# Reworked layer-0 modulation: column-tiled matmuls on a zero-padded conditioning operand, with the setup loads and the first-norm schedule reordered

A Trainium2 kernel in Tile, reviewed for correctness before it was run.

## The reference

~~~python
import math
import jax, jax.numpy as jnp
from jax import lax
import numpy as np
D_MODEL = 1024
BATCH = 1
SEQ = 128
DEPTH = 2
DEC_BATCH = 1
DEC_SEQ = 1024
PAST_LEN = 128
GRID_W = 64
BRANCH_W = 512
N_BRANCH = 3
SSM_P = 16
SSM_G = BRANCH_W // SSM_P
SSM_N = 64
N_DIR = 2
FOURIER_GROUPS = 4
FOURIER_C = BRANCH_W // FOURIER_GROUPS
HEAD_DIM = 64
N_HEADS = BRANCH_W // HEAD_DIM
N_KV = 2
KV_GROUP = N_HEADS // N_KV
KV_W = N_KV * HEAD_DIM
Q_BLOCK = 128
ROPE_THETA = 10000.0
EPS = 1e-6
DT_MIN = 1e-3
DT_MAX = 1e-1
SPLITS = (BRANCH_W, 2 * BRANCH_W, 3 * BRANCH_W, 4 * BRANCH_W, 5 * BRANCH_W,
          5 * BRANCH_W + KV_W, 5 * BRANCH_W + 2 * KV_W)
IN_WIDTH = 6 * BRANCH_W + 2 * KV_W
kernel_name = 'hybrid_s5_fnet_gqa_diffusion_step'
def rmsnorm(x, g):
    x32 = x.astype(jnp.float32)
    y = x32 * lax.rsqrt(jnp.mean(x32 * x32, axis=-1, keepdims=True) + EPS)
    return (y * g.astype(jnp.float32)).astype(x.dtype)
def adaln(cvec, w, b):
    m = jax.nn.silu(cvec) @ w + b
    shift, scale, gate = jnp.split(m[:, None, :], 3, axis=-1)
    return shift, scale, gate
def axial_rope(seq):
    rows = seq // GRID_W
    row = jnp.repeat(jnp.arange(rows), GRID_W).astype(jnp.float32)
    col = jnp.tile(jnp.arange(GRID_W), rows).astype(jnp.float32)
    n_freq = HEAD_DIM // 4
    inv = ROPE_THETA ** (-jnp.arange(n_freq, dtype=jnp.float32) / n_freq)
    ang = jnp.concatenate([row[:, None] * inv, col[:, None] * inv], axis=-1)
    return jnp.cos(ang), jnp.sin(ang)
def apply_rope(x, cos, sin):
    x32 = x.astype(jnp.float32)
    x1, x2 = x32[..., 0::2], x32[..., 1::2]
    c, s = cos[None, :, None, :], sin[None, :, None, :]
    out = jnp.stack([x1 * c - x2 * s, x1 * s + x2 * c], axis=-1)
    return out.reshape(x.shape).astype(x.dtype)
def blocked_attention(q, k, v):
    b, s = q.shape[0], q.shape[1]
    nblk = s // Q_BLOCK
    qb = q.reshape(b, nblk, Q_BLOCK, N_KV, KV_GROUP, HEAD_DIM).transpose(1, 0, 2, 3, 4, 5)
    scale = HEAD_DIM ** -0.5
    def one_block(qi):
        sc = jnp.einsum('bqkgd,bskd->bkgqs', qi, k).astype(jnp.float32) * scale
        p = jax.nn.softmax(sc, axis=-1).astype(v.dtype)
        return jnp.einsum('bkgqs,bskd->bqkgd', p, v)
    o = lax.map(one_block, qb)
    return o.transpose(1, 0, 2, 3, 4, 5).reshape(b, s, N_HEADS * HEAD_DIM)
def s5_discretise(a_re, a_im, log_dt, b_re, b_im):
    lam = lax.complex(a_re.astype(jnp.float32), a_im.astype(jnp.float32))
    dt = jnp.exp(log_dt.astype(jnp.float32))[:, None]
    a_bar = jnp.exp(lam * dt)
    b_mat = lax.complex(b_re.astype(jnp.float32), b_im.astype(jnp.float32))
    b_bar = ((a_bar - 1.0) / lam)[..., None] * b_mat
    return a_bar, b_bar
def s5_scan(u32, a_bar, b_bar, h0, reverse):
    bu = jnp.einsum('bsgp,gnp->bsgn', u32.astype(jnp.complex64), b_bar)
    if h0 is not None:
        first = -1 if reverse else 0
        bu = bu.at[:, first].add(a_bar * h0)
    a = jnp.broadcast_to(a_bar, bu.shape)
    def combine(e1, e2):
        a1, b1 = e1
        a2, b2 = e2
        return a1 * a2, a2 * b1 + b2
    _, hs = lax.associative_scan(combine, (a, bu), axis=1, reverse=reverse)
    return hs
def s5_mixer(u, a_re, a_im, log_dt, b_re, b_im, c_re, c_im, d_skip, h0_f, h0_b):
    b, s, _ = u.shape
    u32 = u.astype(jnp.float32).reshape(b, s, SSM_G, SSM_P)
    y = d_skip.astype(jnp.float32).reshape(SSM_G, SSM_P) * u32
    finals = []
    for d, (h0, rev) in enumerate(((h0_f, False), (h0_b, True))):
        a_bar, b_bar = s5_discretise(a_re[d], a_im[d], log_dt[d], b_re[d], b_im[d])
        hs = s5_scan(u32, a_bar, b_bar, h0, rev)
        c_mat = lax.complex(c_re[d].astype(jnp.float32), c_im[d].astype(jnp.float32))
        y = y + jnp.real(jnp.einsum('bsgn,gpn->bsgp', hs, c_mat))
        finals.append(hs[:, 0] if rev else hs[:, -1])
    return y.reshape(b, s, BRANCH_W).astype(u.dtype), finals
def fourier_mix(u):
    b, s, _ = u.shape
    u32 = u.astype(jnp.float32).reshape(b, s, FOURIER_GROUPS, FOURIER_C)
    z = jnp.real(jnp.fft.fft2(u32, axes=(1, 3), norm='ortho'))
    return z.reshape(b, s, BRANCH_W).astype(u.dtype)
def mixer_layer(x, cvec, lw, ctx_kv, ssm_h0, rope):
    (norm_g, ada_w, ada_b, w_in, a_re, a_im, log_dt, b_re, b_im, c_re, c_im, d_skip,
     glu_w, fnet_w, q_gain, k_gain, w_branch, merge_w, merge_b, w_out) = lw
    b, s, _ = x.shape
    shift, scale, gate = adaln(cvec, ada_w, ada_b)
    h = rmsnorm(x, norm_g) * (1.0 + scale) + shift
    a_in, a_gate, f_in, f_gate, q, k, v, c_gate = jnp.split(h @ w_in, SPLITS, axis=-1)
    h0_f, h0_b = (None, None) if ssm_h0 is None else ssm_h0
    ya, finals = s5_mixer(a_in, a_re, a_im, log_dt, b_re, b_im, c_re, c_im, d_skip, h0_f, h0_b)
    za = jax.nn.gelu(ya) @ glu_w
    ya = za[..., :BRANCH_W] * jax.nn.sigmoid(za[..., BRANCH_W:])
    yf = fourier_mix(f_in) @ fnet_w
    q = rmsnorm(q.reshape(b, s, N_HEADS, HEAD_DIM), q_gain)
    k = rmsnorm(k.reshape(b, s, N_KV, HEAD_DIM), k_gain)
    v = v.reshape(b, s, N_KV, HEAD_DIM)
    if rope is None:
        yc = blocked_attention(q, k, v)
    else:
        cos, sin = rope
        k_all = jnp.concatenate([apply_rope(k, cos, sin), ctx_kv[0]], axis=1)
        v_all = jnp.concatenate([v, ctx_kv[1]], axis=1)
        yc = blocked_attention(apply_rope(q, cos, sin), k_all, v_all)
    branches = jnp.stack([ya * jax.nn.silu(a_gate), yf * jax.nn.silu(f_gate),
                          yc * jax.nn.silu(c_gate)], axis=2)
    proj = jnp.einsum('bsnw,nwd->bsnd', branches, w_branch)
    g = jax.nn.sigmoid(h @ merge_w + merge_b).reshape(b, s, N_BRANCH, D_MODEL)
    merged = jnp.sum(g * proj, axis=2)
    return x + gate * (merged @ w_out), k, v, finals
def setup_inputs(seed: int = 0) -> dict:
    key = jax.random.key(seed)
    ks = jax.random.split(key, 32)
    f32 = jnp.float32
    def nrm(k, shape, scale):
        return jax.random.normal(k, shape, f32) * scale
    a_im = (math.pi * jnp.arange(SSM_N, dtype=f32))[None, None, None, :] + nrm(ks[12], (DEPTH, N_DIR, SSM_G, SSM_N), 0.01)
    return {
        'x_prompt': nrm(ks[0], (BATCH, SEQ, D_MODEL), 1.0),
        'x_sample': nrm(ks[1], (DEC_BATCH, DEC_SEQ, D_MODEL), 1.0),
        'cache_k': nrm(ks[2], (DEC_BATCH, DEPTH, PAST_LEN, N_KV, HEAD_DIM), 1.0),
        'cache_v': nrm(ks[3], (DEC_BATCH, DEPTH, PAST_LEN, N_KV, HEAD_DIM), 1.0),
        'state_ssm': nrm(ks[4], (DEC_BATCH, DEPTH, N_DIR, SSM_G, SSM_N, 2), 0.1),
        'c': nrm(ks[5], (DEC_BATCH, D_MODEL), 1.0),
        'c_ctx': nrm(ks[6], (D_MODEL,), 1.0),
        'norm_g': 1.0 + nrm(ks[7], (DEPTH, D_MODEL), 0.02),
        'ada_w': nrm(ks[8], (DEPTH, D_MODEL, 3 * D_MODEL), D_MODEL ** -0.5),
        'ada_b': nrm(ks[9], (DEPTH, 3 * D_MODEL), 0.02),
        'w_in': nrm(ks[10], (DEPTH, D_MODEL, IN_WIDTH), D_MODEL ** -0.5),
        'ssm_a_re': -0.5 + nrm(ks[11], (DEPTH, N_DIR, SSM_G, SSM_N), 0.01),
        'ssm_a_im': a_im,
        'ssm_log_dt': jax.random.uniform(ks[13], (DEPTH, N_DIR, SSM_G), f32, math.log(DT_MIN), math.log(DT_MAX)),
        'ssm_b_re': nrm(ks[14], (DEPTH, N_DIR, SSM_G, SSM_N, SSM_P), (2 * SSM_P) ** -0.5),
        'ssm_b_im': nrm(ks[15], (DEPTH, N_DIR, SSM_G, SSM_N, SSM_P), (2 * SSM_P) ** -0.5),
        'ssm_c_re': nrm(ks[16], (DEPTH, N_DIR, SSM_G, SSM_P, SSM_N), SSM_N ** -0.5),
        'ssm_c_im': nrm(ks[17], (DEPTH, N_DIR, SSM_G, SSM_P, SSM_N), SSM_N ** -0.5),
        'ssm_d': nrm(ks[18], (DEPTH, BRANCH_W), 1.0),
        'glu_w': nrm(ks[19], (DEPTH, BRANCH_W, 2 * BRANCH_W), BRANCH_W ** -0.5),
        'fnet_w': nrm(ks[20], (DEPTH, BRANCH_W, BRANCH_W), BRANCH_W ** -0.5),
        'q_gain': 1.0 + nrm(ks[21], (DEPTH, HEAD_DIM), 0.02),
        'k_gain': 1.0 + nrm(ks[22], (DEPTH, HEAD_DIM), 0.02),
        'w_branch': nrm(ks[23], (DEPTH, N_BRANCH, BRANCH_W, D_MODEL), BRANCH_W ** -0.5),
        'merge_w': nrm(ks[24], (DEPTH, D_MODEL, N_BRANCH * D_MODEL), D_MODEL ** -0.5),
        'merge_b': nrm(ks[25], (DEPTH, N_BRANCH * D_MODEL), 0.02),
        'w_out': nrm(ks[26], (DEPTH, D_MODEL, D_MODEL), D_MODEL ** -0.5),
        'final_g': 1.0 + nrm(ks[27], (D_MODEL,), 0.02),
    }
def reference(x_prompt, x_sample, cache_k, cache_v, state_ssm, c, c_ctx,
              norm_g, ada_w, ada_b, w_in, ssm_a_re, ssm_a_im, ssm_log_dt,
              ssm_b_re, ssm_b_im, ssm_c_re, ssm_c_im, ssm_d, glu_w, fnet_w,
              q_gain, k_gain, w_branch, merge_w, merge_b, w_out, final_g):
    rope = axial_rope(x_sample.shape[1])
    xp, xs = x_prompt, x_sample
    new_k, new_v, new_s = [], [], []
    for l in range(DEPTH):
        lw = (norm_g[l], ada_w[l], ada_b[l], w_in[l], ssm_a_re[l], ssm_a_im[l], ssm_log_dt[l],
              ssm_b_re[l], ssm_b_im[l], ssm_c_re[l], ssm_c_im[l], ssm_d[l], glu_w[l], fnet_w[l],
              q_gain[l], k_gain[l], w_branch[l], merge_w[l], merge_b[l], w_out[l])
        xp, k_l, v_l, fin = mixer_layer(xp, c_ctx[None, :], lw, None, None, None)
        new_k.append(k_l)
        new_v.append(v_l)
        new_s.append(jnp.stack([jnp.stack([jnp.real(hf), jnp.imag(hf)], axis=-1) for hf in fin], axis=1))
        st = state_ssm[:, l].astype(jnp.float32)
        h0 = lax.complex(st[..., 0], st[..., 1])
        xs, _, _, _ = mixer_layer(xs, c, lw, (cache_k[:, l], cache_v[:, l]), (h0[:, 0], h0[:, 1]), rope)
    y_prompt = rmsnorm(xp, final_g)
    y_sample = rmsnorm(xs, final_g)
    new_cache_k = jnp.stack(new_k, axis=1)
    new_cache_v = jnp.stack(new_v, axis=1)
    new_state_ssm = jnp.stack(new_s, axis=1)
    return (y_prompt, y_sample, new_cache_k, new_cache_v, new_state_ssm)
_drawn_inputs = setup_inputs
def setup_inputs(seed=0):
    import zlib
    import numpy as np
    out = dict(_drawn_inputs(seed))
    spreads = {}
    factors = {'cache_k': 8.0,
     'cache_v': 7.47,
     'state_ssm': 4.549,
     'norm_g': 3.037,
     'ssm_a_re': 4.04,
     'q_gain': 8.0,
     'k_gain': 3.278,
     'merge_b': 8.0,
     'final_g': 3.083}
    for name, (base, spread) in spreads.items():
        noise = np.random.default_rng([zlib.crc32(name.encode()), seed]).standard_normal(out[name].shape)
        drawn = base * np.exp(spread * noise) if base else spread * noise
        out[name] = __import__('jax').numpy.asarray(drawn.astype(out[name].dtype))
    for name, factor in factors.items():
        out[name] = (out[name] * factor).astype(out[name].dtype)
    return out
~~~

## The kernel before

This version passed the check below.

Parts that the change does not touch are left out, as marked.

~~~python
import math
from contextlib import ExitStack, contextmanager
import numpy as np
import concourse.bass as bass
import concourse.tile as tile
from concourse import mybir
F = mybir.dt.float32
R = mybir.dt.float32r
AF = mybir.ActivationFunctionType
OP = mybir.AluOpType
AX = mybir.AxisListType
PSUM = bass.MemoryType.PSUM
DRAM = bass.MemoryType.DRAM
D = 1024
DEPTH = 2
SP = 128
SL = 1024
NT = SP + SL
BW = 512
KD = D // 128
HD = 64
NH = 8
NG = 32
SP_P = 16
NSTATE = 64
EPS = 1e-6
TS = [(0, 384), (384, 384), (768, 384)]
C_AIN, C_AG, C_FIN, C_FG, C_Q, C_KV, C_CG = 0, 512, 1024, 1536, 2048, 2560, 2816
TWO_PI = 2.0 * math.pi
MAGIC = 12582912.0
# ... lines 31 to 35 left out
def shape_constants():
    k = {}
    k["ident"] = np.eye(128, dtype=np.float32)
    m = np.arange(128)
    ang = 2 * np.pi * ((m[:, None] * m[None, :]) % 128) / 128
# ... lines 41 to 48 left out
    odd = np.concatenate([8 * c + 1, 8 * c + 3])
    sc = 1.0 / math.sqrt(1024 * 128)
    tb = []
    for f in (np.cos, np.sin):
        t = np.stack([f(2 * np.pi * ((src[:, None] * out[None, :]) % 1024) / 1024) * sc for out in (even, odd)])
        if f is np.sin:
            t[1, 192] = np.sin(np.pi * odd / 2) * sc
        tb += _split12(t.astype(np.float32))
    k["dft_l"] = np.ascontiguousarray(np.stack(tb).reshape(4, 4, 128, 256).transpose(0, 2, 1, 3))
    pos = np.concatenate([8 * c + 1, 8 * c + 2, 8 * c + 3, 8 * np.arange(65), 8 * c2 + 4])
    out = np.concatenate([8 * c + 1, 8 * c + 2, 8 * c + 3, 8 * c2, 8 * c2 + 4])
    k["alt"] = np.concatenate([np.where(pos % 2 == 0, sc, -sc), np.round(np.cos(np.pi * out / 2)) * sc]).astype(np.float32)[None]
    row = np.repeat(np.arange(SL // 64), 64).astype(np.float32)
    col = np.tile(np.arange(64), SL // 64).astype(np.float32)
    inv = (np.float32(10000.0) ** (-np.arange(16, dtype=np.float32) / np.float32(16))).astype(np.float32)
    a = np.concatenate([row[:, None] * inv, col[:, None] * inv], -1).astype(np.float32)
    co = np.repeat(np.cos(a), 2, axis=1).astype(np.float32)
    si = np.repeat(np.sin(a), 2, axis=1).astype(np.float32)
    si[:, 0::2] *= -1
    t = (8 * c[:, None] + np.arange(8)[None, :])
# ... lines 69 to 73 left out
    k["sel"] = np.tile(np.eye(2, dtype=np.float32), (2, 1))
    return k
PACE = (1, 1)
HELD = 2
NA = 1
QT = 20
def drive(*gens):
    live = [[0.0, g, float(t)] for g, t in gens]
    while live:
        e = min(live, key=lambda x: x[0])
        try:
            e[0] += (next(e[1]) or 1.0) / e[2]
        except StopIteration:
            live.remove(e)
class Program:
    def __init__(self, ctx, tc, I, O, dbg=None):
        self.ctx, self.tc, self.nc, self.I, self.O, self.dbg = ctx, tc, tc.nc, I, O, dbg or {}
        self.perm = ctx.enter_context(tc.tile_pool(name="perm", bufs=1))
        self.ps = ctx.enter_context(tc.tile_pool(name="ps", bufs=1, space=PSUM))
        self.dp = ctx.enter_context(tc.tile_pool(name="dr", bufs=1, space=DRAM))
        self.hh, self.hl = {}, {}
    def sb(self, tag, shape, dtype=F, bufs=1, pool=None):
        return (pool or self.perm).tile(shape, dtype, name=tag, tag=tag, bufs=bufs)
# ... lines 97 to 102 left out
    def pst(self, tag, shape=(128, 512), dtype=F):
        return self.ps.tile(list(shape), dtype, name=tag, tag=tag, bufs={"pd": 2, "pt": 2, "pv": 1, "pa": 1}[tag])
    def dma(self, out, in_):
        if in_.dtype == R:
            out, in_ = out.bitcast(F), in_.bitcast(F)
        return self.nc.sync.dma_start(out, in_)
    def debug(self, name, ap, sl=None):
        if name in self.dbg:
            o = self.dbg[name]
            self.dma(o if sl is None else o[sl], ap)
    def act(self, out, in_, func=AF.Copy, bias=None, scale=None, accum=None):
        kw = {}
# ... lines 115 to 121 left out
    def tt(self, out, a, b, op, e=None):
        return (e or self.nc.vector).tensor_tensor(out=out, in0=a, in1=b, op=op)
    def stt(self, out, a, s, b, op0, op1, e=None, accum=None):
        kw = {} if accum is None else {"accum_out": accum}
        return (e or self.nc.vector).scalar_tensor_tensor(out, a, s, b, op0=op0, op1=op1, **kw)
    def sub_pool(self, out, a, hi):
        return self.tt(out, a, hi.bitcast(F), OP.subtract, e=self.nc.gpsimd)
    def split_sb(self, hi, lo, src):
        self.act(hi, src)
        self.sub_pool(lo, src, hi)
    def split_ps(self, hi, lo, src):
        self.act(hi, src)
        self.tt(lo, src, hi.bitcast(F), OP.subtract)
    def mm3(self, out, w, x, first, last):
        self.mm(out, w[0], x[0], first, False)
        self.mm(out, w[0], x[1], False, False)
        self.mm(out, w[1], x[0], False, last)
    def mm(self, out, w, x, first=True, last=True, **kw):
        return self.nc.tensor.matmul(out, w, x, start=first, stop=last, **kw)
    def tr(self, out, in_, ident=None):
        i = self.ident if ident is None else ident
        n = in_.shape[0]
        return self.nc.tensor.transpose(out, in_, i[:n, :n])
    def setup(self):
        nc, I = self.nc, self.I
        self.ident = self.sb("ident", [128, 128])
        self.dma(self.ident, I["ident"])
        self.load_x(0, 3)
        pdma = nc.gpsimd.dma_start
        self.ones = self.sb("ones", [128, 1])
        nc.vector.memset(self.ones, 1.0)
        self.fold = self.sb("fold", [128, 32])
        for i in range(4):
            nc.vector.tensor_copy(self.fold[32 * i:32 * i + 32], self.ident[32 * i:32 * i + 32, 32 * i:32 * i + 32])
        self.half9 = self.sb("half", [128, 9])
        nc.gpsimd.memset(self.half9, -0.5)
        self.half = self.half9[:, :8]
        vecs = [("c", I["c"][0], 8), ("c_ctx", I["c_ctx"], 8), ("norm_g", I["norm_g"], 16), ("ada_b", I["ada_b"], 48),
                ("merge_b", I["merge_b"], 48)]
        st = self.sb("fvst", [128, 128], pool=self.xp)
        off = 0
        self.fv = {}
        col = self.sb("fv", [128, 128])
        for nm, ap, k in vecs:
            pdma(st[off:off + k], ap.rearrange("l (k p) -> (l k) p" if len(ap.shape) == 2 else "(k p) -> k p", p=128))
            n = k // DEPTH
            for l in range(1 if len(ap.shape) == 1 else DEPTH):
                self.fv[nm, l] = col[:, off + n * l:off + n * l + (n if len(ap.shape) == 2 else k)]
            off += k
        ps = self.pst("pv")
        self.tr(ps[:, :off], st[:off])
        self.act(col[:, :off], ps[:, :off])
        self.mods = {}
        self.silc = self.sb("silc", [128, KD, 2])
        sc = self.silc
        self.act(sc[:, :, 0], self.fv["c_ctx", 0], AF.Silu)
        self.act(sc[:, :, 1], self.fv["c", 0], AF.Silu)
        self.hmb = []
        for l in range(DEPTH):
            t = self.sb(f"hmb{l}", [128, 24])
            nc.vector.tensor_scalar(t, self.fv["merge_b", l], 0.5, None, op0=OP.mult)
            self.hmb.append(t)
        self.dmask = self.sb("dmask", [128, 16])
        pdma(self.dmask, I["dmask"])
        self.identr = self.sb("identr", [128, 128], R)
        pdma(self.identr, I["ident"])
        self.xT_d = [self.dp.tile([D, NT], F, name=f"xTd{l}") for l in range(DEPTH)]
    def vec_cols(self, v):
        st = self.sb("fgst", [8, 128], pool=self.xp)
        self.dma(st, v.rearrange("(k p) -> k p", p=128))
        ps = self.pst("pv")
        self.tr(ps[:, :8], st)
        col = self.sb("fg", [128, 8], pool=self.xp)
        self.act(col, ps[:, :8])
        return col
    def wload(self, ap):
        nk = ap.shape[0] // 128
        st = self.sb("wst", [128, 4, 128], bufs=4)
        self.dma(st[:, :nk], ap.rearrange("(k p) n -> p k n", p=128))
        return st, nk
    def wsplit(self, st, nk):
        hi = self.sb("whi", [128, 4, 128], R, bufs=3)
        lo = self.sb("wlo", [128, 4, 128], R, bufs=3)
        self.act(hi[:, :nk], st[:, :nk])
        self.tt(lo[:, :nk], st[:, :nk], hi[:, :nk].bitcast(F), OP.subtract, e=self.nc.gpsimd)
        return hi, lo
    def dense_start(self):
        self.blocks, self.units, self.uload, self.usplit, self.upos = [], [], {}, {}, 0
        self.nl = self.nsplit = 0
    def dense_add(self, blocks):
        for b in blocks:
            b["u"] = []
            for ap in b["w"]:
                b["u"].append(len(self.units))
                self.units.append(ap)
            self.blocks.append(b)
    def dense_ahead(self, u, la=3, sa=1):
        while self.nl < min(len(self.units), u + la + 1):
            self.uload[self.nl] = self.wload(self.units[self.nl])
            self.nl += 1
        while self.nsplit < min(len(self.units), u + sa + 1):
            self.usplit[self.nsplit] = self.wsplit(*self.uload.pop(self.nsplit))
            self.nsplit += 1
    def dense(self, n):
        for _ in range(n):
            b = self.blocks.pop(0)
            u0 = b["u"][0]
            nk = b["nk"]
# ... lines 230 to 232 left out
            for j in js:
                w = TS[j][1]
                ps = self.pst("pd")
                for k in range(nk):
                    u = u0 + k // 4
                    if k % 4 == 0:
                        self.dense_ahead(u)
                    hi, lo = self.usplit[u]
                    self.mm3(ps[:, :w], (hi[:, k % 4], lo[:, k % 4]), b["rhs"](k, j), k == 0, k == nk - 1)
                    if k % 4 == 3 and k < nk - 1:
                        yield 4 * 3 * 163
                b["evac"](j, ps[:, :w])
                if j == js[-1]:
                    for u in b["u"]:
                        self.usplit.pop(u)
                yield 4 * 3 * 163
    def ada_alloc(self, l):
        if l not in self.mods:
            mod = self.sb(f"mod{l}", [128, 24, 2])
            A = self.sb(f"modA{l}", [128, 8, 2])
            self.mods[l] = dict(mod=mod, A=A, B=mod[:, 0:8], G=mod[:, 16:24])
    def ada_load(self, l, pool, bufs, o, k):
        st = self.sb("aw", [128, 2, 512], bufs=bufs, pool=pool)
        self.dma(st, self.I["ada_w"][l, 256 * k:256 * k + 256, 512 * o:512 * o + 512].rearrange("(a p) n -> p a n", p=128))
        return st
    def ada_first_gen(self, l, pool):
        self.ada_alloc(l)
        mod, A = self.mods[l]["mod"], self.mods[l]["A"]
        units = [2 * q + 8 * p for q in range(4) for p in (1, 0)]
        ld = []
        def load(m):
            st = self.sb("aw", [128, KD, 256], bufs=4, pool=pool)
            for h in range(2):
                self.dma(st[:, 4 * h:4 * h + 4], self.I["ada_w"][l, 512 * h:512 * h + 512, 128 * m:128 * m + 256].rearrange("(k p) n -> p k n", p=128))
            ld.append(st)
        for i in range(4):
            load(units[i])
            self.load_x(3 + i, 4 + i if i < 3 else 9)
        pa = self.ps.tile([128, 3, 512], F, name="pa", tag="pa", bufs=1)
        for i, m in enumerate(units):
            ps = pa[:, i % 3, 0:4].rearrange("p (m c) -> p m c", c=2)
            for b in range(2):
                for k in range(KD):
                    self.mm(ps[:, b], ld[i][:, k, 128 * b:128 * b + 128], self.silc[:, k], k == 0, k == KD - 1)
            if i < 4:
                load(units[i + 4])
            s = slice(m, m + 2)
            self.tt(mod[:, s], ps, self.fv["ada_b", l][:, s][:, :, None].to_broadcast([128, 2, 2]), OP.add)
            if m >= 8:
                g = slice(m - 8, m - 6)
                self.stt(A[:, g], mod[:, s], 1.0, self.fv["norm_g", l][:, g][:, :, None].to_broadcast([128, 2, 2]), OP.add, OP.mult)
            yield i
    def ada_out(self, l, o, pc):
        mod, A = self.mods[l]["mod"], self.mods[l]["A"]
        s = slice(4 * o, 4 * o + 4)
        pcv = pc[:, :8].rearrange("p (m c) -> p m c", c=2)
        self.tt(mod[:, s], pcv, self.fv["ada_b", l][:, s][:, :, None].to_broadcast([128, 4, 2]), OP.add)
        if o in (2, 3):
            g = slice(4 * (o - 2), 4 * (o - 2) + 4)
            self.stt(A[:, g], mod[:, s], 1.0, self.fv["norm_g", l][:, g][:, :, None].to_broadcast([128, 4, 2]), OP.add, OP.mult)
    def ada_side_gen(self, l, pool, parts, bufs=3):
        self.ada_alloc(l)
        units = [(o, k) for o in parts for k in range(4)]
        ld = {}
        for i, (o, k) in enumerate(units):
            while len(ld) < min(bufs - 1, len(units) - i):
                u = i + len(ld)
                ld[u] = self.ada_load(l, pool, bufs, *units[u])
            st = ld.pop(i)
            if k == 0:
                acc = self.sb("aacc", [128, 2, 512], bufs=2, pool=pool)
            for h in range(2):
                for c in range(2):
                    w = self.silc[:, 2 * k + h, c:c + 1]
                    if k == 0 and h == 0:
                        self.nc.vector.tensor_scalar(acc[:, c], st[:, h], w, None, op0=OP.mult)
                    else:
                        self.stt(acc[:, c], st[:, h], w, acc[:, c], OP.mult, OP.add)
            yield 1000
            if k == 3:
                at = self.sb("aT", [128, 2, 4, 4, 32], pool=pool)
                self.nc.vector.transpose(at.rearrange("p c m q r -> p (c m q r)"), acc.rearrange("p c n -> p (c n)"))
                ar = self.sb("aR", [128, 2, 4, 4], pool=pool)
                self.nc.vector.tensor_reduce(ar.rearrange("p c m q -> p (c m q)"), at.rearrange("p c m q r -> p (c m q) r"),
                                             axis=AX.X, op=OP.add)
                pc = self.pst("pt")
                for q in range(4):
                    self.mm(pc[32 * q:32 * q + 32, :8].rearrange("p (m c) -> p c m", c=2), self.fold, ar[:, :, :, q],
                            tile_position=(0, 32 * q))
                self.ada_out(l, o, pc)
    def load_x(self, t0, t1):
        I = self.I
        if t0 == 0:
            self.xt3 = [self.sb(f"hl{j}", [128, KD, 384]).rearrange("p k n -> p (k n)").rearrange("p (t d) -> p t d", t=3) for j in range(3)]
            self.xtok = [self.xt3[t // 3][:, t % 3] for t in range(9)]
        for t in range(t0, t1):
            src = (I["x_prompt"][0] if t == 0 else I["x_sample"][0]).rearrange("(c s) d -> s c d", s=8)
            self.dma(self.xtok[t], src if t == 0 else src[t - 1])
    def x_gen(self, xT, ssq):
        scr = self.sb("hh2", [128, KD, 384]).rearrange("p k n -> p (k n)")
        for t in range(9):
            xt = self.xtok[t]
            o = D * (t % 3)
            self.act(scr[:, o:o + 768], xt[:, :768], AF.Square, accum=ssq[:, 0, t:t + 1])
            self.stt(scr[:, o + 768:o + D], xt[:, 768:], 1.0, xt[:, 768:], OP.mult, OP.mult, accum=ssq[:, 1, t:t + 1])
            for h in range(2):
                ps = self.pst("pt")
                for k in range(4):
                    kk = 4 * h + k
                    self.tr(ps[:, 128 * k:128 * k + 128], xt[:, 128 * kk:128 * kk + 128])
                dst = xT[:, 4 * h:4 * h + 4, 128 * t:128 * t + 128]
                src = ps.rearrange("p (k n) -> p k n", k=4)
                if h == 0:
                    self.act(dst, src)
                else:
                    self.nc.vector.tensor_copy(dst, src)
                yield 4 * 109
    def ssq_alloc(self):
        return [self.sb(f"ssq{j}", [128, 384], pool=self.np_) for j in range(3)]
    def ssq_add(self, acc, j, k, x):
        if k == 0:
            self.act(acc[j], x, AF.Square)
        else:
            sq = self.sb("sq", [128, 384], bufs=2, pool=self.np_)
            self.act(sq, x, AF.Square)
            self.tt(acc[j], acc[j], sq, OP.add)
    def rstd_cols(self, ssq, n):
        ms = self.sb("ms", [128, 9], bufs=2)
        self.nc.vector.tensor_scalar(ms[:, :n], ssq, 1.0 / D, EPS, op0=OP.mult, op1=OP.add)
        r = self.sb("rs", [128, 9], bufs=2)
        self.tt(r[:, :n], ms[:, :n], self.half9[:, :n], OP.pow, e=self.nc.gpsimd)
        return r
    def rstd_rows(self, r, bufs=2):
        pb = self.pst("pt")
        for i in range(3):
            self.tr(pb[:, 128 * i:128 * i + 128], r[:, i:i + 1].to_broadcast([128, 128]))
        rb = self.sb("rb", [128, 384], bufs=bufs, pool=self.np_)
        self.act(rb, pb[:, :384])
        return rb
    def rstd_of(self, acc, j):
        ps = self.pst("pv")
        for i in range(3):
            self.mm(ps[:, i:i + 1], acc[j][:, 128 * i:128 * i + 128], self.ones)
        return self.rstd_cols(ps[:, :3], 3)
    def h_tiles(self, js=(0, 1, 2)):
        for j in js:
            self.hh[j] = self.sb(f"hh{j}", [128, KD, 384], R)
            self.hl[j] = self.sb(f"hl{j}", [128, KD, 384], R)
    def h_unit(self, l, j, k, x, rb, tmp):
        A, B = self.mods[l]["A"], self.mods[l]["B"]
        for (o, w, c) in (((0, 128, 0), (128, 256, 1)) if j == 0 else ((0, 384, 1),)):
            q = slice(o, o + w)
            if rb is None:
                self.nc.vector.tensor_scalar(tmp[:, q], x[:, q], A[:, k, c:c + 1], None, op0=OP.mult)
            else:
                self.stt(tmp[:, q], x[:, q], A[:, k, c:c + 1], rb[:, q], OP.mult, OP.mult)
            self.act(self.hh[j][:, k, q], tmp[:, q], AF.Identity, bias=B[:, k, c:c + 1])
            self.stt(self.hl[j][:, k, q], tmp[:, q], B[:, k, c:c + 1], self.hh[j][:, k, q].bitcast(F), OP.add, OP.subtract)
    def xr_tile(self):
        return self.sb("xr", [128, 384], bufs=3, pool=self.np_)
    def h_gen(self, l, xT, acc, js):
        for j in js:
            self.h_tiles((j,))
            r = self.rstd_of(acc, j)
            yield 4000
            rb = self.rstd_rows(r)
            for k in range(KD):
                self.h_unit(l, j, k, xT[:, k, 384 * j:384 * j + 384], rb, self.xr_tile())
                yield 900
    def rb_first(self, ssq, j):
        c = slice(3 * j, 3 * j + 3)
        self.tt(ssq[:, 0, c], ssq[:, 0, c], ssq[:, 1, c], OP.add)
        self.rb[j] = self.rstd_rows(self.rstd_cols(ssq[:, 0, c], 3), 3)
    def xr_first(self, xT, k):
        self.tt(self.xr0[:, k], xT[:, k, 0:384], self.rb[0], OP.mult)
    def h_first(self, xT, j, k):
        if j == 0:
            self.h_unit(0, j, k, self.xr0[:, k], None, self.xr_tile())
        else:
            self.h_unit(0, j, k, xT[:, k, 384 * j:384 * j + 384], self.rb[j], self.xr_tile())
    def rhs_h(self, k, j):
        return self.hh[j][:, k], self.hl[j][:, k]
    def colblk(self, w, c0, b, nk=8):
        return [w[512 * u:512 * u + 512, c0 + 128 * b:c0 + 128 * b + 128] for u in range(nk // 4)]
    def dma_rows(self, d, b, j, t, store):
        r = slice(128 * b, 128 * b + 128)
        if not isinstance(d, tuple):
            parts = [(d[r, 384 * j:384 * j + 384], t)]
        elif j == 0:
            parts = [(d[0][r], t[:, 0:128]), (d[1][r, 0:256], t[:, 128:384])]
        else:
            parts = [(d[1][r, 384 * j - 128:384 * j + 256], t)]
        for m, v in parts:
            self.dma(*((m, v) if store else (v, m)))
    def store_blocks(self, w, c0, nb, dst, func, rhs=None, nk=8):
# ... lines 428 to 435 left out
    def ssm_setup_gen(self, l):
        nc, I, P = self.nc, self.I, self.gp
        V = nc.vector
        S = {}
        def small(n, shape=(128, 32), tmp=True):
            return self.sb("sst_" + n if tmp else "ss_" + n, list(shape), pool=P if tmp else self.ep if n == "EB" else self.sp)
        lam = {}
# ... lines 443 to 560 left out
    def u_load(self, a_d, o):
        U = self.sb("ssU", [128, 8, 145], bufs=2, pool=self.gp)
# ... lines 563 to 574 left out
    def state_gen(self, l, a_d):
# ... lines 576 to 581 left out
        for i in range(8):
# ... lines 583 to 590 left out
            BA = self.sb("ss_BA", [128, 2, 4, 128], bufs=1, pool=self.gp)
# ... lines 592 to 597 left out
            U = Us[i // 2]
            for q in range(4):
                g = g0 + q
                ps = self.pst("pv") if q % 2 else self.ps.tile([128, 3, 512], F, name="pa", tag="pa", bufs=1)[:, 0]
# ... lines 602 to 610 left out
    def scan_gen(self, l):
        S, H = self.S, self.H
        for k in range(128):
            n = 2 if k < 16 else 1
            if n == 2:
                cur, nxt = H[:, :, :, k:k + 18:17], H[:, :, :, k + 1:k + 19:17]
                AR = S["AR"][:, :, :, None].to_broadcast([128, 2, 32, 2])
                AI = S["AI"][:, :, :, None].to_broadcast([128, 2, 32, 2])
            else:
                cur, nxt = H[:, :, :, k + 17:k + 18], H[:, :, :, k + 18:k + 19]
                AR, AI = S["AR"][:, :, :, None], S["AI"][:, :, :, None]
# ... lines 622 to 629 left out
    def finals(self, l):
        H = self.H
# ... lines 632 to 639 left out
    def ssm_out_gen(self, l, a_d, y_d):
        nc, S, H = self.nc, self.S, self.H
        tp_d = self.dp.tile([8, 128, 8, 128], F, name=f"tpd{l}")
        Er, Ei = S["EC"][:, 0], S["EC"][:, 1]
        Cr, Cn = S["Cre"], S["Cim"]
        CK = self.sb("ss_CK", [128, 2, 4, 15, 16], pool=self.gp)
# ... lines 646 to 649 left out
        U = {}
        def coef(i):
            g0 = 4 * i
            CA = self.sb("ss_CA", [128, 2, 4, 16, 8], bufs=3, pool=self.gp)
# ... lines 654 to 662 left out
        def toeplitz(i):
# ... lines 664 to 671 left out
            KV = self.sb("ss_KV", [128, 240], bufs=2, pool=self.gp)
# ... lines 673 to 678 left out
            T = self.sb("ss_TP", [128, 4, 16, 8], bufs=2, pool=self.gp)
# ... lines 680 to 682 left out
        for x in range(10):
# ... lines 684 to 694 left out
            if i % 2 == 0:
                Y = self.sb("ss_Y", [128, 8, 145], bufs=1, pool=self.gp)
            for q in range(4):
                g = g0 + q
                if q % 2 == 0:
                    pp = self.pst("pv") if q else self.ps.tile([128, 3, 512], F, name="pa", tag="pa", bufs=1)[:, 0]
# ... lines 701 to 715 left out
    def qkv_tables(self, l):
# ... lines 717 to 721 left out
        CG = self.sb("qk_CG", [128, 2, 8, 64], pool=P)
        SG = self.sb("qk_SG", [128, 2, 8, 64], pool=P)
# ... lines 724 to 732 left out
    def qkv_gen(self, l, qs_d, k_d, v_d, halves):
# ... lines 734 to 736 left out
        for half in halves:
            W = [[self.sb(f"qkW{u}{p}", [128, 4, 384], R, pool=P) for p in range(2)] for u in range(2)]
            def load(half, i):
                st = self.sb("jt", [128, 384], bufs=3)
                c0 = C_Q + 384 * (1 - half)
# ... lines 742 to 769 left out
            def post2(t, ps, rs):
# ... lines 771 to 805 left out
                def tail():
                    pa = self.ps.tile([128, 3, 512], R, name="pa", tag="pa", bufs=1)
# ... lines 808 to 859 left out
    def k_split(self, k3, t, k_d):
        P = self.gp
# ... lines 862 to 885 left out
    def fnet_gen(self, l, f_d, zf):
        nc, P = self.nc, self.gp
        V = nc.vector
        for g in range(4):
            X = self.sb("fn_X", [128, NT], bufs=2, pool=P)
            self.dma(X, f_d[128 * g:128 * g + 128, :])
            EO = self.sb("fn_EO", [128, 1028], bufs=1, pool=P)
            E, O = EO[:, 0:514], EO[:, 514:1028]
# ... lines 894 to 901 left out
            GF = self.sb("fn_G", [128, 4, 256], bufs=1, pool=P)
# ... lines 903 to 913 left out
            AB = self.sb("fn_AB", [128, 2, 8, 128], R, bufs=1, pool=P)
# ... lines 915 to 929 left out
            pq = self.ps.tile([128, 3, 512], F, name="pa", tag="pa", bufs=1)
# ... lines 931 to 938 left out
            Z = self.sb("fn_X", [128, NT], bufs=2, pool=P)
            Q = self.sb("fn_Q", [128, 512], bufs=1, pool=P)
# ... lines 941 to 956 left out
    def softmax(self, src, n, P):
# ... lines 958 to 964 left out
        nc.vector.tensor_scalar(P[:, :n], P[:, :n], mx[:, 2:3], None, op0=OP.mult)
    def pv_out(self, pv, n, dst):
        t = self.sb("at_t", [64, 256], bufs=1, pool=self.gp)
        self.act(t[:, :n], pv[64:128, :n])
        self.tt(dst, pv[0:64, :n], t[:, :n], OP.add)
    def attn_gen(self, l, qs_d, k_d, v_d, sgc_d, zc_d):
        nc, G = self.nc, self.gp
        KV, Q, Y, PT = {}, {}, {}, {}
# ... lines 973 to 988 left out
        def scores(i):
            h, s = i
            K = KV["k", h // 4]
            ps = self.ps.tile([128, 3, 512], F, name="pa", tag="pa", bufs=1)
# ... lines 993 to 995 left out
            P = self.sb("at_P", [128, 1152], bufs=2, pool=G)
            self.softmax(ps[:, :, :384], 1152, P)
            return P
        def trans(i, P):
# ... lines 1000 to 1002 left out
            T = PT[h, s // 2]
# ... lines 1004 to 1009 left out
        def pvm(h, p):
            T = PT.pop((h, p))
# ... lines 1012 to 1019 left out
        def prompt():
# ... lines 1021 to 1031 left out
            ps = self.ps.tile([128, 3, 512], F, name="pa", tag="pa", bufs=1)
# ... lines 1033 to 1038 left out
            P = self.sb("at_P", [128, 1152], bufs=2, pool=G)
# ... lines 1040 to 1048 left out
            T = [self.sb(f"at_PT{a}", [128, 9, 256], R, pool=G).rearrange("p k n -> p (k n)") for a in range(2)]
# ... lines 1050 to 1126 left out
    def pool(self, attr, l, sfx=""):
        with self.tc.tile_pool(name=f"{attr}{sfx}{l}", bufs=1) as p:
            setattr(self, attr, p)
            yield
    def run_all(self, g):
        for _ in g:
            pass
# ... lines 1134 to 1136 left out
    def beside(self, a, b, n):
        for _ in a:
            yield from self.some(b, n)
        yield from b
    def run_some(self, g, n):
        for _ in range(n):
            next(g, None)
# ... lines 1144 to 1147 left out
    def layer(self, l, cs):
        nc, I = self.nc, self.I
        w_in = I["w_in"][l]
        dt_ = lambda n, shape, ty=F: self.dp.tile(list(shape), ty, name=f"{n}{l}")
# ... lines 1152 to 1226 left out
        G = self.mods[l]["G"]
        nx = {}
        def out_blocks(js):
            out = []
            for b in range(8):
                def ev(j, ps, b=b):
# ... lines 1233 to 1239 left out
                    if l + 1 == DEPTH:
                        self.act(xo[:, b, s], xo[:, b, s], AF.Identity, scale=self.fgain[:, b:b + 1])
                        if j == 2:
                            if b == 0:
                                pa = self.ps.tile([128, 3, 512], F, name="pa", tag="pa", bufs=1)
# ... lines 1245 to 1273 left out
        self.dense_add(out_blocks((2,)))
        run = self.run_all
        with self.spool:
            with self.epool:
# ... lines 1278 to 1282 left out
                if l == 0:
                    for k in range(KD):
                        self.dma(self.xT_d[0][128 * k:128 * k + 128, :], self.xT0[:, k])
                with self.pool("gp", l, "m"):
                    drive((self.dense(4), 47), (self.state_gen(l, a_d), 29))
            with self.pool("qp", l):
                with self.pool("gp", l, "q"):
# ... lines 1290 to 1293 left out
                    q = qkv()
                    self.run_some(q, 8)
                    drive((self.scan_gen(l), 103), (self.dense(12), 140))
                    drive((q, 78), (self.dense(2), 21))
# ... lines 1298 to 1309 left out
        with self.pool("gp", l, "a"):
# ... lines 1311 to 1319 left out
            for k in self.attn_gen(l, qs_d, k_d, v_d, sg_d[2], zc_d):
                self.run_some(m, k)
            run(m)
        with self.pool("gp", l, "c"):
            zt["c"] = self.sb("A1", [128, 2, 4, NT], R)
            run(self.zload_gen(zc_d, zt["c"]))
            if l + 1 < DEPTH:
                run(self.dense(1))
                drive((self.dense(7), 41), (self.ada_side_gen(l + 1, self.gp, (2, 0, 3, 1)), 10))
            else:
                run(self.dense(8))
            self.h_tiles()
            self.mh, self.ml = dict(self.hh), dict(self.hl)
            run(self.dense(8))
        if l + 1 < DEPTH:
            self.open_ssm(l + 1)
        self.np_ = cs.enter_context(self.tc.tile_pool(name=f"np{l}", bufs=1))
        if l + 1 == DEPTH:
            self.xp = cs.enter_context(self.tc.tile_pool(name="xp2", bufs=1))
            self.fgain = self.vec_cols(I["final_g"])
        nx["x"] = self.sb("A1", [128, KD, NT])
        nx["acc"] = self.ssq_alloc()
        if l + 1 < DEPTH:
            with self.pool("gp", l + 1, "s"):
                drive((self.dense(8), 62), (self.ssm_setup_gen(l + 1), 2))
        else:
            run(self.dense(8))
        if l + 1 < DEPTH:
            side = self.h_gen(l + 1, nx["x"], nx["acc"], (0, 1))
        else:
            side = self.final_gen(nx["x"], nx["acc"], (0, 1))
        drive((self.dense(8), 31), (side, 20 if l + 1 < DEPTH else 35))
        for nm, dd in (("ad", a_d), ("yd", y_d), ("fd", f_d), ("zad", za_d), ("zbd", zb_d), ("zcd", zc_d), ("sgd0", sg_d[0]), ("td1", t_d[1])):
            if isinstance(dd, tuple):
                self.debug(f"{nm}{l}", dd[0], (slice(None), slice(0, SP)))
                self.debug(f"{nm}{l}", dd[1], (slice(None), slice(SP, NT)))
            else:
                self.debug(f"{nm}{l}", dd)
        return nx["x"], nx["acc"]
    def final_gen(self, xT, acc, js):
        nc = self.nc
        yp = self.O[0][0].rearrange("(c s) d -> s c d", s=8)
        ys = self.O[1][0].rearrange("(c s) d -> s c d", s=8)
        for j in js:
            ps = self.pst("pd" if j == 2 else "pv")
            for i in range(3):
                self.mm(ps[:, i:i + 1], acc[j][:, 128 * i:128 * i + 128], self.ones)
            r = self.rstd_cols(ps[:, :3], 3)
            yield 2000
            for i in range(3):
                yo = self.sb("yo", [128, D], bufs=3, pool=self.xp)
                t = 3 * j + i
                for h in range(2):
                    c = slice(512 * h, 512 * h + 512)
                    if j == 2:
                        pt = self.tail[i][h]
                    else:
                        pt = self.pst("pt")
                        for k in range(4):
                            self.tr(pt[:, 128 * k:128 * k + 128], xT[:, 4 * h + k, 128 * t:128 * t + 128])
                    if h == 0:
                        self.act(yo[:, c], pt, AF.Identity, scale=r[:, i:i + 1])
                    else:
                        nc.vector.tensor_scalar(yo[:, c], pt, r[:, i:i + 1], None, op0=OP.mult)
                    self.dma((yp if t == 0 else ys[t - 1])[..., c], yo[:, c])
                    yield 4 * 109
    def run(self):
        self.open_ssm(0)
        with ExitStack() as cs:
            self.np_ = cs.enter_context(self.tc.tile_pool(name="np", bufs=1))
            self.xp = cs.enter_context(self.tc.tile_pool(name="xp", bufs=1))
            self.setup()
            self.xT0 = xT = self.sb("A1", [128, KD, NT])
            ssq = self.sb("ssqt", [128, 2, 9], pool=self.xp)
            self.rb = {}
            self.xr0 = self.sb("xr0", [128, KD, 384], pool=self.xp)
            ada = self.ada_first_gen(0, self.xp)
            xg = self.x_gen(xT, ssq)
            self.run_some(xg, 6)
            self.h_tiles((0,))
            self.rb_first(ssq, 0)
            for q in range(4):
                self.run_some(ada, 2)
                for k in (2 * q, 2 * q + 1):
                    self.xr_first(xT, k)
                    self.h_first(xT, 0, k)
                if q < 3:
                    self.run_some(xg, 4)
                if q == 1:
                    self.h_tiles((1,))
                    self.rb_first(ssq, 1)
                if q == 2:
                    self.run_all(xg)
                    self.h_tiles((2,))
                    self.rb_first(ssq, 2)
                if q > 0:
                    for k in (2 * q - 2, 2 * q - 1):
                        self.h_first(xT, 1, k)
            for k in (6, 7):
                self.h_first(xT, 1, k)
            for k in range(KD):
                self.h_first(xT, 2, k)
        for l in range(DEPTH):
            for j in range(3):
                self.debug(f"hh{l}", self.hh[j].bitcast(F), (slice(None), slice(None), slice(384 * j, 384 * j + 384)))
            with ExitStack() as cs:
                xT, acc = self.layer(l, cs)
                if l + 1 < DEPTH:
                    self.run_all(self.h_gen(l + 1, xT, acc, (2,)))
                else:
                    self.run_all(self.final_gen(xT, acc, (2,)))
_INS = ["x_prompt", "x_sample", "cache_k", "cache_v", "state_ssm", "c", "c_ctx", "norm_g", "ada_w", "ada_b", "w_in",
        "ssm_a_re", "ssm_a_im", "ssm_log_dt", "ssm_b_re", "ssm_b_im", "ssm_c_re", "ssm_c_im", "ssm_d", "glu_w", "fnet_w",
        "q_gain", "k_gain", "w_branch", "merge_w", "merge_b", "w_out", "final_g"]
_OUTS = [(1, 128, 1024), (1, 1024, 1024), (1, 2, 128, 2, 64), (1, 2, 128, 2, 64), (1, 2, 2, 32, 64, 2)]
def kernel(**inputs):
    import concourse.bacc as bacc
    from concourse.bass_utils import run_bass_kernel_spmd
    nc = bacc.Bacc("TRN2", target_bir_lowering=False, num_devices=1)
    arrays, I = {}, {}
    named = [(n, np.ascontiguousarray(inputs[n])) for n in _INS]
    named += [("k_" + n, np.ascontiguousarray(a, np.float32)) for n, a in shape_constants().items()]
    for n, a in named:
        arrays[f"in_{n}_dram"] = a
        I[n.removeprefix("k_") if n.startswith("k_") and n not in _INS else n] = nc.dram_tensor(
            f"in_{n}_dram", a.shape, mybir.dt.from_np(a.dtype), kind="ExternalInput").ap()
    O = [nc.dram_tensor(f"out_{i}_dram", s, F, kind="ExternalOutput").ap() for i, s in enumerate(_OUTS)]
    with tile.TileContext(nc) as tc, ExitStack() as ctx:
        Program(ctx, tc, I, O).run()
    r = run_bass_kernel_spmd(nc, [arrays], core_ids=[0])
    return tuple(r.results[0][f"out_{i}_dram"] for i in range(len(_OUTS)))
~~~

## The change

The layer-0 adaLN product now uses the small conditioning vectors as the stationary operand and streams `ada_w` as a 512-wide moving operand. Four 32-column PE tiles hold partial sums, and a small `fold4` matmul folds and transposes them into the column layout that `ada_out` expects. `c` and `c_ctx` are loaded and transposed ahead of the other vectors, so the SiLU operand is ready early. The weights stream through seven 4 KiB buffers per partition in the part order (2, 0, 3, 1), with the token loads spaced between them, and the first-norm work follows that order.

~~~diff
--- before.py
+++ after.py
@@ -145,36 +145,43 @@
     def setup(self):
         nc, I = self.nc, self.I
         self.ident = self.sb("ident", [128, 128])
         self.dma(self.ident, I["ident"])
-        self.load_x(0, 3)
         pdma = nc.gpsimd.dma_start
         self.ones = self.sb("ones", [128, 1])
         nc.vector.memset(self.ones, 1.0)
         self.fold = self.sb("fold", [128, 32])
         for i in range(4):
             nc.vector.tensor_copy(self.fold[32 * i:32 * i + 32], self.ident[32 * i:32 * i + 32, 32 * i:32 * i + 32])
+        self.fold4 = self.sb("fold4", [128, 2], pool=self.xp)
+        nc.vector.tensor_reduce(self.fold4, self.ident.rearrange("p (q c) -> p c q", c=32)[:, 0:2], axis=AX.X, op=OP.add)
         self.half9 = self.sb("half", [128, 9])
         nc.gpsimd.memset(self.half9, -0.5)
         self.half = self.half9[:, :8]
-        vecs = [("c", I["c"][0], 8), ("c_ctx", I["c_ctx"], 8), ("norm_g", I["norm_g"], 16), ("ada_b", I["ada_b"], 48),
-                ("merge_b", I["merge_b"], 48)]
-        st = self.sb("fvst", [128, 128], pool=self.xp)
-        off = 0
         self.fv = {}
-        col = self.sb("fv", [128, 128])
-        for nm, ap, k in vecs:
-            pdma(st[off:off + k], ap.rearrange("l (k p) -> (l k) p" if len(ap.shape) == 2 else "(k p) -> k p", p=128))
-            n = k // DEPTH
-            for l in range(1 if len(ap.shape) == 1 else DEPTH):
-                self.fv[nm, l] = col[:, off + n * l:off + n * l + (n if len(ap.shape) == 2 else k)]
-            off += k
-        ps = self.pst("pv")
-        self.tr(ps[:, :off], st[:off])
-        self.act(col[:, :off], ps[:, :off])
+        vecs = [[("c", I["c"][0], 8), ("c_ctx", I["c_ctx"], 8)], [("norm_g", I["norm_g"], 16), ("ada_b", I["ada_b"], 48), ("merge_b", I["merge_b"], 48)]]
+        for i, vs in enumerate(vecs):
+            n = sum(k for _, _, k in vs)
+            st = self.sb(f"fvst{i}", [n, 128], pool=self.xp)
+            col = self.sb(f"fv{i}", [128, n])
+            off = 0
+            for nm, ap, k in vs:
+                (pdma if i else self.dma)(st[off:off + k], ap.rearrange("l (k p) -> (l k) p" if len(ap.shape) == 2 else "(k p) -> k p", p=128))
+                m = k // DEPTH
+                for l in range(1 if len(ap.shape) == 1 else DEPTH):
+                    self.fv[nm, l] = col[:, off + m * l:off + m * l + (m if len(ap.shape) == 2 else k)]
+                off += k
+            ps = self.pst("pv")
+            self.tr(ps[:, :n], st)
+            self.act(col, ps[:, :n])
+            if i == 0:
+                self.load_x(0, 3)
         self.mods = {}
+        self.silp = self.sb("silp", [128, KD, 32], pool=self.xp)
+        nc.gpsimd.memset(self.silp, 0.0)
         self.silc = self.sb("silc", [128, KD, 2])
         sc = self.silc
+        nc.vector.tensor_copy(self.silp[:, :, 0:2], sc)
         self.act(sc[:, :, 0], self.fv["c_ctx", 0], AF.Silu)
         self.act(sc[:, :, 1], self.fv["c", 0], AF.Silu)
         self.hmb = []
         for l in range(DEPTH):
@@ -254,35 +261,36 @@
     def ada_load(self, l, pool, bufs, o, k):
         st = self.sb("aw", [128, 2, 512], bufs=bufs, pool=pool)
         self.dma(st, self.I["ada_w"][l, 256 * k:256 * k + 256, 512 * o:512 * o + 512].rearrange("(a p) n -> p a n", p=128))
         return st
-    def ada_first_gen(self, l, pool):
+    def ada_first_gen(self, l, pool, parts):
         self.ada_alloc(l)
-        mod, A = self.mods[l]["mod"], self.mods[l]["A"]
-        units = [2 * q + 8 * p for q in range(4) for p in (1, 0)]
-        ld = []
-        def load(m):
-            st = self.sb("aw", [128, KD, 256], bufs=4, pool=pool)
+        units = [(o, k) for o in parts for k in range(4)]
+        bufs, ld = 7, {}
+        def load(i):
+            ld[i] = self.ada_load(l, pool, bufs, *units[i])
+            if i % 4 == 3:
+                for t in ((3,), (4, 5), (6,), (7, 8))[i // 4]:
+                    self.load_x(t, t + 1)
+        for i in range(bufs):
+            load(i)
+        pa = self.ps.tile([128, 3, 512], F, name="pa", tag="pa", bufs=1)
+        for i, (o, k) in enumerate(units):
+            ps = pa[:, i // 4 % 3]
+            st = ld.pop(i)
             for h in range(2):
-                self.dma(st[:, 4 * h:4 * h + 4], self.I["ada_w"][l, 512 * h:512 * h + 512, 128 * m:128 * m + 256].rearrange("(k p) n -> p k n", p=128))
-            ld.append(st)
-        for i in range(4):
-            load(units[i])
-            self.load_x(3 + i, 4 + i if i < 3 else 9)
-        pa = self.ps.tile([128, 3, 512], F, name="pa", tag="pa", bufs=1)
-        for i, m in enumerate(units):
-            ps = pa[:, i % 3, 0:4].rearrange("p (m c) -> p m c", c=2)
-            for b in range(2):
-                for k in range(KD):
-                    self.mm(ps[:, b], ld[i][:, k, 128 * b:128 * b + 128], self.silc[:, k], k == 0, k == KD - 1)
-            if i < 4:
-                load(units[i + 4])
-            s = slice(m, m + 2)
-            self.tt(mod[:, s], ps, self.fv["ada_b", l][:, s][:, :, None].to_broadcast([128, 2, 2]), OP.add)
-            if m >= 8:
-                g = slice(m - 8, m - 6)
-                self.stt(A[:, g], mod[:, s], 1.0, self.fv["norm_g", l][:, g][:, :, None].to_broadcast([128, 2, 2]), OP.add, OP.mult)
-            yield i
+                q = 2 * (k % 2) + h
+                self.mm(ps[32 * q:32 * q + 32], self.silp[:, 2 * k + h], st[:, h], k < 2, k >= 2, tile_position=(0, 32 * q))
+            if i + bufs < len(units):
+                load(i + bufs)
+            if k == 3:
+                row = self.sb("adarow", [128, 512], bufs=1, pool=pool)
+                self.act(row, ps)
+                pc = self.pst("pv")
+                for b in range(4):
+                    self.mm(pc[:, 2 * b:2 * b + 2], row[:, 128 * b:128 * b + 128], self.fold4)
+                self.ada_out(l, o, pc)
+                yield o
     def ada_out(self, l, o, pc):
         mod, A = self.mods[l]["mod"], self.mods[l]["A"]
         s = slice(4 * o, 4 * o + 4)
         pcv = pc[:, :8].rearrange("p (m c) -> p m c", c=2)
@@ -1392,31 +1400,34 @@
             self.xT0 = xT = self.sb("A1", [128, KD, NT])
             ssq = self.sb("ssqt", [128, 2, 9], pool=self.xp)
             self.rb = {}
             self.xr0 = self.sb("xr0", [128, KD, 384], pool=self.xp)
-            ada = self.ada_first_gen(0, self.xp)
+            ada = self.ada_first_gen(0, self.xp, (2, 0, 3, 1))
             xg = self.x_gen(xT, ssq)
             self.run_some(xg, 6)
             self.h_tiles((0,))
             self.rb_first(ssq, 0)
-            for q in range(4):
-                self.run_some(ada, 2)
-                for k in (2 * q, 2 * q + 1):
-                    self.xr_first(xT, k)
-                    self.h_first(xT, 0, k)
-                if q < 3:
-                    self.run_some(xg, 4)
-                if q == 1:
-                    self.h_tiles((1,))
-                    self.rb_first(ssq, 1)
-                if q == 2:
-                    self.run_all(xg)
-                    self.h_tiles((2,))
-                    self.rb_first(ssq, 2)
-                if q > 0:
-                    for k in (2 * q - 2, 2 * q - 1):
-                        self.h_first(xT, 1, k)
-            for k in (6, 7):
+            for k in range(KD):
+                self.xr_first(xT, k)
+            next(ada)
+            self.run_some(xg, 2)
+            next(ada)
+            self.run_some(xg, 4)
+            self.h_tiles((1,))
+            self.rb_first(ssq, 1)
+            for j in range(2):
+                for k in range(4):
+                    self.h_first(xT, j, k)
+            next(ada)
+            self.run_some(xg, 2)
+            next(ada)
+            for k in range(4, 8):
+                self.h_first(xT, 0, k)
+            self.run_all(xg)
+            self.run_all(ada)
+            self.h_tiles((2,))
+            self.rb_first(ssq, 2)
+            for k in range(4, 8):
                 self.h_first(xT, 1, k)
             for k in range(KD):
                 self.h_first(xT, 2, k)
         for l in range(DEPTH):
~~~

## The check

The check is the build for the chip, then a run in the instruction-level simulator with its race detector on. The run must end, and the outputs must be finite and agree with the reference within bounds. The ways it can end:

A. it passes
B. a data race: two accesses to the same memory (SBUF, PSUM or DRAM) that nothing orders, a PSUM bank conflict among them
C. a semaphore race: a wait that different increments can meet, or an increment or clear that is not ordered with a wait and can change what the wait sees
D. deadlock or hang: instructions wait on each other for ever, whether the build finds the cycle, the simulator stops, or the run times out
E. NaN or inf turns up in an output or on the way
F. wrong values: finite, but they differ from the reference by more than the check allows
G. a read of memory that was never written or still holds another tile's data, or an access out of bounds
H. the build refuses the kernel: no space, an operand or instruction that the hardware rules do not allow, or a check of the builder such as low-precision accumulation
I. the chip stops the program with an error

## The review, before the run

**Order of writes around `silp` and `silc` (least trust).** `setup` now runs, in this order:
- `nc.gpsimd.memset(self.silp, 0.0)`
- `self.silc = self.sb("silc", [128, KD, 2])`
- `nc.vector.tensor_copy(self.silp[:, :, 0:2], sc)`
- `self.act(sc[:, :, 0], ..., AF.Silu)` and `self.act(sc[:, :, 1], ..., AF.Silu)`

`sc` is `silc`, and nothing writes it before the copy. Tile derives dependencies from program order. The copy therefore has no producer for `sc`, and the two activations become write-after-read successors that must wait for it. Reordering cannot repair this, because the recorded edge points the wrong way.

`silc` has its own tag in `perm` with one buffer, so no earlier tile has filled those bytes. The copy reads 8 × 2 fp32 values per partition that were never written, which the simulator fills with NaN.

No later line refreshes `silp`. `ada_first_gen` uses `self.silp[:, 2 * k + h]` as the stationary operand, so rows 32q and 32q+1 of every `ps` would be NaN. `fold4` carries them into `mod` and `A`, and from there into every `h` tile. Even with finite leftovers in that memory, the modulation would be wrong. `ada_side_gen` reads `silc` itself after the activations and is unaffected.

The failure could be reported at the read, as NaN further on, or by the builder, since a tile gets its slot at its first write and this one is read first. The read itself is the first event.

**Column-tiled accumulation: safe.** Unit `k` covers rows 256k to 256k+255, and half `h` matches `silp[:, 2k+h]`. With `q = 2 * (k % 2) + h`, k=0 and k=2 share quadrants 0 and 1, and k=1 and k=3 share quadrants 2 and 3. `start` is `k < 2` and `stop` is `k >= 2`, so each quadrant gets exactly one start and one accumulation. The Trainium skill's PSUM page makes the region cleared by a starting matmul the bank times the written quadrants, so the four open groups do not clear each other. Each output is 512 fp32, one bank. All 128 rows are written before `self.act(row, ps)`.

**Fold: safe.** `fold4[p, c]` is 1 exactly when p mod 32 equals c. The matmul gives `out[m, c]` as the sum over q of `row[32q+c, 128b+m]`, at column 2b+c, which is the layout `ada_out` reads. The memset makes the 30 padding columns zero.

**PSUM reuse: safe.** Part 1 returns to bank 0 of `pa` after part 2's read, which Tile orders. `pv` has one slot, and each use is evacuated before the next allocation.

**`aw` slots: safe.** Seven buffers are prefetched. `load(i + 7)` follows the matmuls of unit i, so the reused slot has its reader already traced. Loads 3, 7, 11 and 15 carry x tiles 3, then 4 and 5, then 6, then 7 and 8. `x_gen` has reached t=2, 3, 5, 6 and 8 only after the matching loads are traced.

**`hl`/`hh` aliasing: safe.** `h_tiles((1,))` comes after 12 `x_gen` steps, which is t=0 to 5. `h_tiles((2,))` follows `run_all(xg)`, so the `hh2` scratch and the third x buffer are finished.

**Modulation order: safe.** Columns 0 to 3 of `A` and `B` come from parts 2 and 0, before the first `h_first` calls. Columns 4 to 7 come from parts 3 and 1, before the later ones.

**Vector staging: safe.** The groups have 16 and 112 rows. The slices for `c`, `c_ctx`, `norm_g`, `ada_b` and `merge_b` match their offsets.

**Space: safe by estimate.** `aw` falls from 32 to 28 KiB per partition. `silp`, `adarow` and the extra staging tile add about 3.5 KiB.

Chances: A 2%, B 1%, C 1%, D 5%, E 26%, F 3%, G 57%, H 4%, I 1%.

Forecast: G.

## The result

The version read memory that it had not written, or went out of bounds.

~~~text
RuntimeError: Attempt to read data for sbuf tensor silc_111 (id: 19) accessed memory that's uninitialized
~~~

## The repair

A later version passed the same check. Against the failing version:

~~~diff
--- before.py
+++ after.py
@@ -174,21 +174,21 @@
             self.tr(ps[:, :n], st)
             self.act(col, ps[:, :n])
             if i == 0:
                 self.load_x(0, 3)
         self.mods = {}
         self.silp = self.sb("silp", [128, KD, 32], pool=self.xp)
         nc.gpsimd.memset(self.silp, 0.0)
         self.silc = self.sb("silc", [128, KD, 2])
         sc = self.silc
-        nc.vector.tensor_copy(self.silp[:, :, 0:2], sc)
         self.act(sc[:, :, 0], self.fv["c_ctx", 0], AF.Silu)
         self.act(sc[:, :, 1], self.fv["c", 0], AF.Silu)
+        nc.vector.tensor_copy(self.silp[:, :, 0:2], sc)
         self.hmb = []
         for l in range(DEPTH):
             t = self.sb(f"hmb{l}", [128, 24])
             nc.vector.tensor_scalar(t, self.fv["merge_b", l], 0.5, None, op0=OP.mult)
             self.hmb.append(t)
         self.dmask = self.sb("dmask", [128, 16])
         pdma(self.dmask, I["dmask"])
         self.identr = self.sb("identr", [128, 128], R)
         pdma(self.identr, I["ident"])
~~~

## Why

**The fault.** The change adds a padded copy of the conditioning operand and fills it too early. In `setup` the order is `self.silc = self.sb("silc", [128, KD, 2])`, then `nc.vector.tensor_copy(self.silp[:, :, 0:2], sc)`, then the two activations `self.act(sc[:, :, 0], self.fv["c_ctx", 0], AF.Silu)` and `self.act(sc[:, :, 1], self.fv["c", 0], AF.Silu)`. `sc` is `silc`, and those two activations are the only writes to it in the printed code. The copy stands in front of both.

**How the message arises.** Tile tracks dependencies from the order in which the code issues instructions. When the copy is traced, `silc` has no writer, so the copy waits for no producer of it. The activations come later and write what the copy reads, so they wait for the copy. The order is fixed: the copy runs first in every run.

The copy reads 8 × 2 = 16 fp32 values on each of 128 partitions. `silc` lies in `perm` under its own tag with one buffer, and nothing has been written to it. The run stopped with "Attempt to read data for sbuf tensor silc_111 (id: 19) accessed memory that's uninitialized". The message names the tensor and not the instruction. The copy is the only read of `silc` in the printed code that precedes its writes; `ada_side_gen`, the other reader, is traced long after them.

The version before the change had no such copy. Its `ada_first_gen` passed `self.silc[:, k]` straight to the matmuls, after the activations.

**What would have followed (not run).** Nothing writes `silp` again after the copy, and `self.silp[:, 2 * k + h]` is the stationary operand of every column-tiled matmul in `ada_first_gen`. The unwritten values would have gone through `row`, `fold4` and `ada_out` into `mod` and `A`, and from there into the layer-0 `h` tiles.

**The repair.** It moves one line: `nc.vector.tensor_copy(self.silp[:, :, 0:2], sc)` now follows both activations. The copy then reads two written columns and waits for both writers. It still follows `nc.gpsimd.memset(self.silp, 0.0)`, so columns 0 and 1 hold the SiLU values and the other 30 stay zero.

This cures the fault and does not merely silence the check. A memset of `silc` would have ended the complaint and left `silp` without the SiLU values (not run). The move puts the right data in `silp`, and the later version's outputs agree with the reference.

**What is unrelated.** The repair leaves the rest of the change as it was: the column-tiled matmuls, `fold4`, the seven `aw` buffers, the spaced token loads, the split vector staging and the new first-norm schedule. These passed the same check once the copy was moved.

**Not settled.** The failing run ended at the read, so it does not show what the outputs would have been.

## On a chip

Yes, by the code: the copy is always ordered before the two activations, so `silp` would take whatever bytes lay in SBUF, and the layer-0 modulation and all that depends on it would be wrong unless those bytes happened to hold the SiLU values. No chip run is shown, and nothing shown says what those bytes would hold.

## The review in hindsight

The review was right in both cause and letter. The deciding step was to write out the `setup` lines in program order and ask who had written `sc` when the copy was traced: "The copy therefore has no producer for `sc`, and the two activations become write-after-read successors that must wait for it." It then checked two ways out, that an earlier tile might have filled the bytes or that a later line might refresh `silp`, and closed both.

It put E at 26% because NaN would spread from the copy, and chose G because the read comes first. The message confirms that order. The places it called safe in the column tiling, the fold, the buffer counts and the schedule are borne out by the repaired version, which keeps them and passes.

## What to carry to other kernels

When a change adds a derived copy of an operand, such as a padded or recast version, find the source's last write and check that the copy stands after it in the code. Tile builds its edges from program order, so a consumer placed before its producer becomes a write-after-read pair, and the generated waits hold the wrong order in place. A source allocated a line above its first read deserves a look for the write between the two.
